# Placement of the last recurrent-state stores on the ScalarE queue, with conditional-expression statements and optional FFN weight splits rewritten

A Trainium2 kernel in raw Bass, reviewed for correctness before it was run.

## The reference

~~~python
import jax, jax.numpy as jnp
from jax import lax
import numpy as np
D_MODEL = 1024
BATCH = 1
SEQ = 1024
DEPTH = 2
DEC_BATCH = 8
DEC_SEQ = 1
PAST_LEN = 8192
PAGE_SIZE = 128
N_EVEN = (DEPTH + 1) // 2
N_ODD = DEPTH // 2
D_MIX = D_MODEL
D_HALF = D_MIX // 2
H_A = 4
DV_A = D_HALF // H_A
DK_A = DV_A // 2
GLA_RANK = 16
GLA_TAU = 16.0
H_B = 4
DV_B = D_HALF // H_B
DK_B = DV_B // 2
ROPE_BASE = 10000.0
H_C = 4
DK_C = D_HALF // H_C
DV_C = D_HALF // H_C
D_RG = D_HALF
RG_BLOCKS = 8
RG_BW = D_RG // RG_BLOCKS
RG_C = 8.0
CONV_W = 4
D_FF = (8 * D_MODEL + 3 * 256 - 1) // (3 * 256) * 256
CHUNK = 64
EPS = 1e-6
EVEN_SIZES = (H_A * DK_A, H_A * DK_A, H_A * DV_A, D_HALF, GLA_RANK,
              H_B * DK_B, H_B * DK_B, H_B * DV_B, D_HALF)
ODD_SIZES = (H_C * DK_C, H_C * DK_C, H_C * DV_C, H_C, H_C, H_C * DV_C, D_RG, D_RG)
D_IN_EVEN = sum(EVEN_SIZES)
D_IN_ODD = sum(ODD_SIZES)
kernel_name = "hybrid_gla_retnet_mlstm_rglru_step"
def _split_points(sizes):
    return [int(s) for s in np.cumsum(sizes)[:-1]]
def rmsnorm(x, g):
    xf = x.astype(jnp.float32)
    y = xf * lax.rsqrt(jnp.mean(xf * xf, axis=-1, keepdims=True) + EPS)
    return (y * g).astype(x.dtype)
def head_rmsnorm(o, g):
    B, L, H, d = o.shape
    of = o.astype(jnp.float32)
    y = of * lax.rsqrt(jnp.mean(of * of, axis=-1, keepdims=True) + EPS)
    return y.reshape(B, L, H * d) * g
def head_groupnorm(o, g):
    B, L, H, d = o.shape
    of = o.astype(jnp.float32)
    mu = jnp.mean(of, axis=-1, keepdims=True)
    c = of - mu
    y = c * lax.rsqrt(jnp.mean(c * c, axis=-1, keepdims=True) + EPS)
    return y.reshape(B, L, H * d) * g
def rope(x, pos):
    half = x.shape[-1] // 2
    inv = ROPE_BASE ** (-jnp.arange(half, dtype=jnp.float32) / half)
    ang = pos.astype(jnp.float32)[:, None] * inv[None, :]
    cos = jnp.cos(ang)[None, :, None, :]
    sin = jnp.sin(ang)[None, :, None, :]
    x1, x2 = x[..., :half], x[..., half:]
    return jnp.concatenate([x1 * cos - x2 * sin, x1 * sin + x2 * cos], axis=-1)
def chunk_len(L):
    return CHUNK if L % CHUNK == 0 else L
def to_chunks(t, c):
    B, L = t.shape[:2]
    return jnp.moveaxis(t.reshape(B, L // c, c, *t.shape[2:]), 1, 0)
def from_chunks(t):
    t = jnp.moveaxis(t, 0, 1)
    return t.reshape(t.shape[0], -1, *t.shape[3:])
def gla_scan(q, k, v, logf, S0):
    c = chunk_len(q.shape[1])
    causal = jnp.tril(jnp.ones((c, c), dtype=bool))
    def step(S, inp):
        qc, kc, vc, gc = inp
        b = jnp.cumsum(gc, axis=1)
        o_inter = jnp.einsum('bthk,bhkv->bthv', qc * jnp.exp(b), S)
        diff = b[:, :, None] - b[:, None, :]
        decay = jnp.exp(jnp.where(causal[None, :, :, None, None], diff, -jnp.inf))
        scores = jnp.einsum('bthk,bshk,btshk->bhts', qc, kc, decay)
        o_intra = jnp.einsum('bhts,bshv->bthv', scores, vc)
        b_last = b[:, -1]
        k_dec = kc * jnp.exp(b_last[:, None] - b)
        S_new = S * jnp.exp(b_last)[..., None] + jnp.einsum('bshk,bshv->bhkv', k_dec, vc)
        return S_new, o_inter + o_intra
    S, o = lax.scan(step, S0.astype(jnp.float32),
                    (to_chunks(q, c), to_chunks(k, c), to_chunks(v, c), to_chunks(logf, c)))
    return from_chunks(o), S.astype(S0.dtype)
def retention_scan(q, k, v, log_gamma, S0):
    c = chunk_len(q.shape[1])
    t = jnp.arange(c, dtype=jnp.float32)
    diff = t[:, None] - t[None, :]
    decay = jnp.where(diff[None] >= 0,
                      jnp.exp(jnp.maximum(diff, 0.0)[None] * log_gamma[:, None, None]), 0.0)
    q_dec = jnp.exp((t + 1.0)[:, None] * log_gamma[None, :])
    k_dec = jnp.exp((c - 1.0 - t)[:, None] * log_gamma[None, :])
    g_chunk = jnp.exp(c * log_gamma)
    def step(S, inp):
        qc, kc, vc = inp
        o_inter = jnp.einsum('bthk,bhkv->bthv', qc * q_dec[None, :, :, None], S)
        scores = jnp.einsum('bthk,bshk->bhts', qc, kc) * decay[None]
        o_intra = jnp.einsum('bhts,bshv->bthv', scores, vc)
        S_new = S * g_chunk[None, :, None, None] + jnp.einsum(
            'bshk,bshv->bhkv', kc * k_dec[None, :, :, None], vc)
        return S_new, o_inter + o_intra
    S, o = lax.scan(step, S0.astype(jnp.float32), (to_chunks(q, c), to_chunks(k, c), to_chunks(v, c)))
    return from_chunks(o), S.astype(S0.dtype)
def mlstm_scan(q, k, v, ig, logf, C0, n0, m0):
    c = chunk_len(q.shape[1])
    causal = jnp.tril(jnp.ones((c, c), dtype=bool))
    def step(carry, inp):
        C, n, m = carry
        qc, kc, vc, ic, fc = inp
        b = jnp.cumsum(fc, axis=1)
        a = ic - b
        m_t = jnp.maximum(b + m[:, None], b + lax.cummax(a, axis=1))
        w_state = jnp.exp(b + m[:, None] - m_t)
        logw = b[:, :, None] + a[:, None, :] - m_t[:, :, None]
        w_intra = jnp.exp(jnp.where(causal[None, :, :, None], logw, -jnp.inf))
        scores = jnp.einsum('bthk,bshk->btsh', qc, kc) * w_intra
        num = w_state[..., None] * jnp.einsum('bthk,bhkv->bthv', qc, C) + \
            jnp.einsum('btsh,bshv->bthv', scores, vc)
        den = w_state * jnp.einsum('bthk,bhk->bth', qc, n) + jnp.sum(scores, axis=2)
        h = num / jnp.maximum(jnp.abs(den), jnp.exp(-m_t))[..., None]
        m_last = m_t[:, -1]
        w_s_last = jnp.exp(b[:, -1] + m - m_last)
        w_k = jnp.exp(b[:, -1:] + a - m_last[:, None])
        kw = kc * w_k[..., None]
        C_new = C * w_s_last[..., None, None] + jnp.einsum('bshk,bshv->bhkv', kw, vc)
        n_new = n * w_s_last[..., None] + jnp.sum(kw, axis=1)
        return (C_new, n_new, m_last), h
    (C, n, m), h = lax.scan(
        step, (C0.astype(jnp.float32), n0.astype(jnp.float32), m0.astype(jnp.float32)),
        (to_chunks(q, c), to_chunks(k, c), to_chunks(v, c), to_chunks(ig, c), to_chunks(logf, c)))
    return from_chunks(h), C.astype(C0.dtype), n.astype(n0.dtype), m.astype(m0.dtype)
def causal_conv(x, buf, w, bias):
    L = x.shape[1]
    xp = jnp.concatenate([buf.astype(x.dtype), x], axis=1)
    y = bias + sum(xp[:, j:j + L] * w[j] for j in range(CONV_W))
    return y, xp[:, -(CONV_W - 1):]
def rglru(x, h0, w_r, b_r, w_i, b_i, lam):
    B, L, _ = x.shape
    xb = x.reshape(B, L, RG_BLOCKS, RG_BW)
    r = jax.nn.sigmoid(jnp.einsum('blnc,ncd->blnd', xb, w_r).reshape(B, L, D_RG) + b_r)
    i = jax.nn.sigmoid(jnp.einsum('blnc,ncd->blnd', xb, w_i).reshape(B, L, D_RG) + b_i)
    log_a = -RG_C * r * jax.nn.softplus(-lam)
    a = jnp.exp(log_a)
    u = jnp.sqrt(-jnp.expm1(2.0 * log_a)) * (i * x)
    def combine(e1, e2):
        a1, b1 = e1
        a2, b2 = e2
        return a1 * a2, a2 * b1 + b2
    A, Bc = lax.associative_scan(combine, (a, u), axis=1)
    h = A * h0.astype(jnp.float32)[:, None] + Bc
    return h, h[:, -1].astype(h0.dtype)
def retention_log_gamma():
    return jnp.log1p(-jnp.exp2(-5.0 - jnp.arange(H_B, dtype=jnp.float32)))
def mixer_even(h, pos, S_gla, S_ret, w_in, w_lr, b_lr, gn_gla, gn_ret, w_out):
    B, L, _ = h.shape
    proj = (h @ w_in).astype(jnp.float32)
    gq, gk, gv, gg, glr, rq, rk, rv, rg = jnp.split(proj, _split_points(EVEN_SIZES), axis=-1)
    q = gq.reshape(B, L, H_A, DK_A) * DK_A ** -0.5
    k = gk.reshape(B, L, H_A, DK_A)
    v = gv.reshape(B, L, H_A, DV_A)
    logf = (jax.nn.log_sigmoid(glr @ w_lr + b_lr) / GLA_TAU).reshape(B, L, H_A, DK_A)
    o_a, S_gla_new = gla_scan(q, k, v, logf, S_gla)
    o_a = head_rmsnorm(o_a, gn_gla) * jax.nn.silu(gg)
    q = rope(rq.reshape(B, L, H_B, DK_B), pos) * DK_B ** -0.5
    k = rope(rk.reshape(B, L, H_B, DK_B), pos)
    v = rv.reshape(B, L, H_B, DV_B)
    o_b, S_ret_new = retention_scan(q, k, v, retention_log_gamma(), S_ret)
    o_b = head_groupnorm(o_b, gn_ret) * jax.nn.silu(rg)
    out = jnp.concatenate([o_a, o_b], axis=-1).astype(h.dtype) @ w_out
    return out, S_gla_new, S_ret_new
def mixer_odd(h, C, n, m, h_rg, conv_buf, w_in, b_ig, b_fg, gn_ml, conv_w, conv_b,
              w_r, b_r, w_i, b_i, lam, w_out):
    B, L, _ = h.shape
    proj = (h @ w_in).astype(jnp.float32)
    mq, mk, mv, mi, mf, mo, rx, rgate = jnp.split(proj, _split_points(ODD_SIZES), axis=-1)
    q = mq.reshape(B, L, H_C, DK_C) * DK_C ** -0.5
    k = mk.reshape(B, L, H_C, DK_C)
    v = mv.reshape(B, L, H_C, DV_C)
    ig = mi + b_ig
    logf = jax.nn.log_sigmoid(mf + b_fg)
    o_c, C_new, n_new, m_new = mlstm_scan(q, k, v, ig, logf, C, n, m)
    o_c = head_rmsnorm(o_c, gn_ml) * jax.nn.sigmoid(mo)
    xc, conv_new = causal_conv(rx, conv_buf, conv_w, conv_b)
    o_d, h_new = rglru(xc, h_rg, w_r, b_r, w_i, b_i, lam)
    o_d = o_d * jax.nn.gelu(rgate, approximate=True)
    out = jnp.concatenate([o_c, o_d], axis=-1).astype(h.dtype) @ w_out
    return out, C_new, n_new, m_new, h_new, conv_new
def swiglu(h, w_up, w_down):
    g, u = jnp.split(h @ w_up, 2, axis=-1)
    return (jax.nn.silu(g) * u) @ w_down
def run_trunk(x, pos, s_gla, s_ret, s_C, s_n, s_m, s_h, s_conv, w):
    (norm_mix, norm_ffn, norm_final,
     even_w_in, even_w_lr, even_b_lr, even_gn_gla, even_gn_ret, even_w_out,
     odd_w_in, ml_b_i, ml_b_f, odd_gn_ml, rg_conv_w, rg_conv_b, rg_w_r, rg_b_r, rg_w_i, rg_b_i,
     rg_lam, odd_w_out, ffn_w_up, ffn_w_down) = w
    gla_l, ret_l, C_l, n_l, m_l, h_l, conv_l = [], [], [], [], [], [], []
    for layer in range(DEPTH):
        hn = rmsnorm(x, norm_mix[layer])
        if layer % 2 == 0:
            e = layer // 2
            mix, sg, sr = mixer_even(hn, pos, s_gla[e], s_ret[e], even_w_in[e], even_w_lr[e],
                                     even_b_lr[e], even_gn_gla[e], even_gn_ret[e], even_w_out[e])
            gla_l.append(sg)
            ret_l.append(sr)
        else:
            o = layer // 2
            mix, c_, n_, m_, h_, cv = mixer_odd(hn, s_C[o], s_n[o], s_m[o], s_h[o], s_conv[o],
                                                odd_w_in[o], ml_b_i[o], ml_b_f[o], odd_gn_ml[o],
                                                rg_conv_w[o], rg_conv_b[o], rg_w_r[o], rg_b_r[o],
                                                rg_w_i[o], rg_b_i[o], rg_lam[o], odd_w_out[o])
            C_l.append(c_)
            n_l.append(n_)
            m_l.append(m_)
            h_l.append(h_)
            conv_l.append(cv)
        x = x + mix
        x = x + swiglu(rmsnorm(x, norm_ffn[layer]), ffn_w_up[layer], ffn_w_down[layer])
    return (rmsnorm(x, norm_final), jnp.stack(gla_l), jnp.stack(ret_l), jnp.stack(C_l),
            jnp.stack(n_l), jnp.stack(m_l), jnp.stack(h_l), jnp.stack(conv_l))
def setup_inputs(seed: int = 0) -> dict:
    key = jax.random.key(seed)
    ks = iter(jax.random.split(key, 48))
    def nrm(shape, scale):
        return jax.random.normal(next(ks), shape, jnp.float32) * scale
    def gain(shape):
        return 1.0 + 0.05 * jax.random.normal(next(ks), shape, jnp.float32)
    a_rg = jax.random.uniform(next(ks), (N_ODD, D_RG), jnp.float32, minval=0.9, maxval=0.999)
    return {
        "x_prompt": nrm((BATCH, SEQ, D_MODEL), 1.0),
        "x_sample": nrm((DEC_BATCH, DEC_SEQ, D_MODEL), 1.0),
        "state_gla": nrm((N_EVEN, DEC_BATCH, H_A, DK_A, DV_A), 1.0),
        "state_ret": nrm((N_EVEN, DEC_BATCH, H_B, DK_B, DV_B), 1.0),
        "state_mlstm_C": nrm((N_ODD, DEC_BATCH, H_C, DK_C, DV_C), 1.0),
        "state_mlstm_n": nrm((N_ODD, DEC_BATCH, H_C, DK_C), 1.0),
        "state_mlstm_m": nrm((N_ODD, DEC_BATCH, H_C), 2.0),
        "state_rglru_h": nrm((N_ODD, DEC_BATCH, D_RG), 0.5),
        "state_rglru_conv": nrm((N_ODD, DEC_BATCH, CONV_W - 1, D_RG), 1.0),
        "norm_mix": gain((DEPTH, D_MODEL)),
        "norm_ffn": gain((DEPTH, D_MODEL)),
        "norm_final": gain((D_MODEL,)),
        "even_w_in": nrm((N_EVEN, D_MODEL, D_IN_EVEN), D_MODEL ** -0.5),
        "even_w_lr": nrm((N_EVEN, GLA_RANK, H_A * DK_A), GLA_RANK ** -0.5),
        "even_b_lr": nrm((N_EVEN, H_A * DK_A), 0.1),
        "even_gn_gla": gain((N_EVEN, D_HALF)),
        "even_gn_ret": gain((N_EVEN, D_HALF)),
        "even_w_out": nrm((N_EVEN, D_MIX, D_MODEL), D_MIX ** -0.5),
        "odd_w_in": nrm((N_ODD, D_MODEL, D_IN_ODD), D_MODEL ** -0.5),
        "ml_b_i": nrm((N_ODD, H_C), 0.1),
        "ml_b_f": jnp.linspace(3.0, 6.0, H_C, dtype=jnp.float32)[None, :] + nrm((N_ODD, H_C), 0.01),
        "odd_gn_ml": gain((N_ODD, D_HALF)),
        "rg_conv_w": nrm((N_ODD, CONV_W, D_RG), CONV_W ** -0.5),
        "rg_conv_b": nrm((N_ODD, D_RG), 0.02),
        "rg_w_r": nrm((N_ODD, RG_BLOCKS, RG_BW, RG_BW), RG_BW ** -0.5),
        "rg_b_r": nrm((N_ODD, D_RG), 0.1),
        "rg_w_i": nrm((N_ODD, RG_BLOCKS, RG_BW, RG_BW), RG_BW ** -0.5),
        "rg_b_i": nrm((N_ODD, D_RG), 0.1),
        "rg_lam": jnp.log(a_rg) - jnp.log1p(-a_rg),
        "odd_w_out": nrm((N_ODD, D_MIX, D_MODEL), D_MIX ** -0.5),
        "ffn_w_up": nrm((DEPTH, D_MODEL, 2 * D_FF), D_MODEL ** -0.5),
        "ffn_w_down": nrm((DEPTH, D_FF, D_MODEL), D_FF ** -0.5),
    }
def reference(x_prompt, x_sample, state_gla, state_ret, state_mlstm_C, state_mlstm_n,
              state_mlstm_m, state_rglru_h, state_rglru_conv,
              norm_mix, norm_ffn, norm_final,
              even_w_in, even_w_lr, even_b_lr, even_gn_gla, even_gn_ret, even_w_out,
              odd_w_in, ml_b_i, ml_b_f, odd_gn_ml, rg_conv_w, rg_conv_b, rg_w_r, rg_b_r,
              rg_w_i, rg_b_i, rg_lam, odd_w_out, ffn_w_up, ffn_w_down):
    w = (norm_mix, norm_ffn, norm_final,
         even_w_in, even_w_lr, even_b_lr, even_gn_gla, even_gn_ret, even_w_out,
         odd_w_in, ml_b_i, ml_b_f, odd_gn_ml, rg_conv_w, rg_conv_b, rg_w_r, rg_b_r,
         rg_w_i, rg_b_i, rg_lam, odd_w_out, ffn_w_up, ffn_w_down)
    Bp, Lp = x_prompt.shape[0], x_prompt.shape[1]
    dt = state_gla.dtype
    (y_p, gla_p, ret_p, C_p, n_p, m_p, h_p, conv_p) = run_trunk(
        x_prompt, jnp.arange(Lp, dtype=jnp.int32),
        jnp.zeros((N_EVEN, Bp, H_A, DK_A, DV_A), dt),
        jnp.zeros((N_EVEN, Bp, H_B, DK_B, DV_B), dt),
        jnp.zeros((N_ODD, Bp, H_C, DK_C, DV_C), dt),
        jnp.zeros((N_ODD, Bp, H_C, DK_C), dt),
        jnp.zeros((N_ODD, Bp, H_C), dt),
        jnp.zeros((N_ODD, Bp, D_RG), dt),
        jnp.zeros((N_ODD, Bp, CONV_W - 1, D_RG), dt),
        w)
    (y_s, gla_s, ret_s, C_s, n_s, m_s, h_s, conv_s) = run_trunk(
        x_sample, PAST_LEN + jnp.arange(x_sample.shape[1], dtype=jnp.int32),
        state_gla, state_ret, state_mlstm_C, state_mlstm_n, state_mlstm_m,
        state_rglru_h, state_rglru_conv, w)
    return (y_p, y_s, gla_p, ret_p, C_p, n_p, m_p, h_p, conv_p,
            gla_s, ret_s, C_s, n_s, m_s, h_s, conv_s)
_drawn_inputs = setup_inputs
def setup_inputs(seed=0):
    import zlib
    import numpy as np
    out = dict(_drawn_inputs(seed))
    spreads = {}
    factors = {'odd_gn_ml': 3.642, 'rg_b_r': 2.674}
    for name, (base, spread) in spreads.items():
        noise = np.random.default_rng([zlib.crc32(name.encode()), seed]).standard_normal(out[name].shape)
        drawn = base * np.exp(spread * noise) if base else spread * noise
        out[name] = __import__('jax').numpy.asarray(drawn.astype(out[name].dtype))
    for name, factor in factors.items():
        out[name] = (out[name] * factor).astype(out[name].dtype)
    return out
~~~

## The kernel before

This version passed the check below.

Parts that the change does not touch are left out, as marked.

~~~python
from contextlib import ExitStack
import numpy as np
import concourse.bass as bass
from concourse import mybir
F32 = mybir.dt.float32
F32R = mybir.dt.float32r
ALU = mybir.AluOpType
ACT = mybir.ActivationFunctionType
P = 128
D = 1024
KT = D // P
TP = 1024
NS = 8
GS = 4
NT = TP + NS
NCH = 3
CW = NT // NCH
C = 64
NC = TP // C
REF = C // 2 - 1
DFF = 2816
NF = DFF // P
NG = NF // 2
EPS = 1e-6
TAU = 16.0
HD = 128
DK = 64
SCALE_O = DK ** -0.5
SCALE_M = 128 ** -0.5
RG_C = 8.0
BIG = 1e30
B_IN, B_GATE, B_OUT, B_FFN = 0, 16, 24, 32
NB = B_FFN + 3 * NF
UE = dict(small=0, in0=1, z=3, in2=5, rot=11, in8=15, mean=23, gate=27, out=43, ffn=51)
UO = dict(small=0, in0=2, rg=18, gate=26, gate_rg=34, out=38, ffn=46)
N_FFN_UNITS = 2 * NF + NG * KT
U_LAYER = (0, UE["ffn"] + N_FFN_UNITS)
PC = {}
# ... lines 39 to 46 left out
NPC = _columns()
CC_ID, CC_ONE, NCC = 0, 128, 256
CE_MASK, CE_PERM, CE_EQ, CE_EK, CE_F, CE_FS, NCE = 0, 512, 640, 768, 896, 928, 944
CO_SEL, CO_CAP, NCO = 0, 512, 768
class Count:
# ... lines 52 to 61 left out
    def v(self):
        return self.c if self.i is None or not self.m else self.i * self.m + self.c
def wait(eng, sem, n):
    if isinstance(n, Count):
        if n.i is None or not n.m:
            if n.c > 0:
                eng.wait_ge(sem, n.c)
# ... lines 69 to 73 left out
def build(nc, a, o):
    ctx = ExitStack()
    with ctx:
# ... lines 77 to 86 left out
        ROW = 4 * NT
# ... lines 88 to 107 left out
        T = [at(f"T{i}", [P, NT], F32, treg + i * ROW) for i in range(6)]
# ... lines 109 to 124 left out
        S = at("S", [P, 512], F32, treg + 2 * ROW)
# ... lines 126 to 131 left out
        FT = at("FT", [P, 64], F32, sreg + 4096)
# ... lines 133 to 135 left out
        SB = [at(f"SB{s}", [P, 512], F32, treg + 2048 * s) for s in range(GS)]
        KM = [at(f"KM{s}", [P, 512], F32, treg + 3 * ROW + 2048 * s) for s in range(GS)]
        VtS = at("VtS", [P, 1024], F32, dreg)
        KtS = at("KtS", [P, 512], F32, dreg + 8192)
        R = at("R", [P, 4 * TP], F32, dreg)
        LI, LF, BB, MM, AA = (at(n, [P, NT], F32, treg + i * ROW) for i, n in enumerate(("LI", "LF", "BB", "MM", "AA")))
# ... lines 142 to 175 left out
        ps = ctx.enter_context(nc.psum_tensor("ps", [P, 8, 512], F32))
        def sem(name):
            return ctx.enter_context(nc.semaphore(name))
# ... lines 179 to 189 left out
        s_sq_ok = sem("sq_ok")
        s_acc_ok = sem("acc_ok")
        s_nrm_mm = sem("nrm_mm")
        s_nrm_ev = sem("nrm_ev")
# ... lines 194 to 230 left out
        s_gact_ok = sem("gact_ok")
        s_gmul_ok = sem("gmul_ok")
        s_mh_ok = sem("mh_ok")
        s_ml_ok = sem("ml_ok")
# ... lines 235 to 344 left out
        def _(pe):
# ... lines 346 to 389 left out
            def norm_sum(n):
                pe.wait_ge(s_acc_ok, 8 * (n + 1))
                for c in range(NCH):
                    wait(pe, s_nrm_ev, 3 * n + c - 1)
# ... lines 394 to 428 left out
            VT = ps[:, 0:2, :].rearrange("p a b -> p (a b)")
            KTb, SC, OB = ps[:, 2, :], ps[:, 3, :], ps[:, 4, :]
            KV = ps[:, 5:7, :].rearrange("p a b -> p (a b)")
# ... lines 432 to 510 left out
            def scan_odd():
                u0, U = layer_units(1)
                pe.wait_ge(s_unit_evac, u0 + U["rg"])
                BC = ps[:, 0:2, :].rearrange("p a b -> p (a b)")
# ... lines 515 to 658 left out
                                    e = (hid + k) * NT + c * CW
                                    mm = pe.matmul(bank[:, c, :], wt[:, w], src[:, e:e + CW], start=first, stop=last)
                        mm.then_inc(s_unit_done, 1)
                g0 = NG * L
                up(Count(ffn_up_unit(L, 0)), Count(ffn_block(L, 0)), True)
                with pe.Fori(0, (NG - 1) // 2) as i:
                    for h in range(2):
                        up(Count(ffn_up_unit(L, 1 + h), 24, i), Count(ffn_block(L, 1 + h), 12, i))
                        down(Count(ffn_down_unit(L, h), 24, i), Count(ffn_block(L, 1 + h) + 4, 12, i), 2 * h,
                             Count(g0 + h, 2, i))
                down(Count(ffn_down_unit(L, NG - 1)), Count(ffn_block(L, NG - 1) + 6), 0, Count(g0 + NG - 1))
            pe.wait_ge(s_const_in, 32)
            pe.wait_ge(s_ft_in, 80)
            in_even()
            scan_even()
            sample_even()
            gates(0)
            out_proj(0)
            ffn(0)
            in_odd()
            scan_odd()
            sample_odd()
            rglru()
            gates(1)
            out_proj(1)
            ffn(1)
            norm_sum(4)
        @block.scalar
        def _(act):
            def split_hi(n, slot, gi, free):
                if gi is not None:
                    wait(act, s_gained, gi + 1)
                else:
                    act.wait_ge(s_raw1 if n.c % 2 else s_raw0, (n.half() + 1).times(16).v)
                if free is not None:
                    wait(act, s_unit_done, free + 1)
                act.activation(slot[:], wraw[n.c % 2][:], ACT.Copy).then_inc(s_whi_ok, 1)
            def residual_tiles(n, src, first=0, last=KT):
                for m in range(first, last):
                    residual_tile(n, Count(m), src(m), m)
            def residual_tile(n, m, src, k):
                wait(act, s_res_ready, m + (8 * n + 1))
                if n < 4:
                    act.activation(tile2(xh, m), src, ACT.Copy).then_inc(s_xhi_ok, 1)
                wait(act, s_acc_ok, m + (8 * n - 1)) if (n or k > 1) else None
                act.activation(T[3 + k % 2][:], src, ACT.Square).then_inc(s_sq_ok, 1)
            def norm_root(n):
                act.wait_ge(s_nrm_ev, 3 * n + 3)
                act.activation(rs[:], rs[:], ACT.Sqrt).then_inc(s_nrm_sqrt, 1)
            def in_split(L, j, i=None, step=0):
                n = Count(NB * L + j + 2, step, i)
                gi = Count(gained_before(L, j + 2), step, i)
                split_hi(n, whu[n.c % 2], gi, Count(unit_of_in(L, j), step, i))
            def small_hi(k):
                act.wait_ge(s_sm_gain, k)
                act.activation(smh[:], sm_raw[:], ACT.Copy).then_inc(s_sm_hi, 1)
            def in_even():
                act.dma_start(ce[:], a["ce"]).then_inc(s_ft_in, 16)
                act.dma_start(wlr[0:16, :], a["wlr"]).then_inc(s_ft_in, 16)
                act.dma_start(cosT[:], a["cosT"]).then_inc(s_ft_in, 16)
                act.dma_start(sinT[:], a["sinT"]).then_inc(s_ft_in, 16)
                act.dma_start(sm_raw[:], a["wsm"][0]).then_inc(s_ft_in, 16)
                small_hi(1)
                for j in range(2):
                    split_hi(Count(j), whu[j], Count(j), None)
                residual_tiles(0, lambda m: tile2(y, m))
                norm_root(0)
                for j in range(2):
                    in_split(0, j)
                for j in range(2):
                    act.wait_ge(s_lf_abs, j + 1)
                    act.activation(tile2(lns, j), tile2(lns, j), ACT.Exp, scale=-1.0)
                act.drain()
                for j in range(2):
                    act.activation(tile2(lns, j), tile2(lns, j), ACT.Ln, bias=1.0).then_inc(s_lf_ln, 1)
                act.wait_ge(s_fs_exp, 2)
                act.activation(FT[:, 0:32], ft1[:], ACT.Exp, scale=1.0 / TAU)
                fs = Bt[:].rearrange("p (j t) -> p j t", j=2)[:, :, TP:NT]
                act.activation(FsT[:, 0:16].rearrange("p (j b) -> p j b", j=2), fs, ACT.Exp,
                               scale=1.0 / TAU).then_inc(s_ft_exp, 1)
                with act.Fori(0, 3) as i:
                    for h in range(2):
                        in_split(0, 2 + h, i, 2)
                with act.Fori(0, 4) as i:
                    for h in range(2):
                        in_split(0, 8 + h, i, 2)
            def scan_even():
                def stage(c, p, n):
                    bt = Bt[:].rearrange("p (j t) -> p j t", j=2)[:, :, bass.ds(n.times(C).v, C)]
# ... lines 748 to 809 left out
                    if b == GS - 1:
                        load_after_store(b)
                for p in range(GS):
                    act.wait_ge(state_out[p], 16 * (before + NS // GS))
                act.wait_ge(s_store_ok, 16 if L == 0 else 16 * 4)
            def gates(L):
                n_it = 4 if L == 0 else 2
                u0, U = layer_units(L)
                act.wait_ge(s_soev_ok, NS // GS * (L + 1))
                if L == 0:
                    act.wait_ge(s_cm_ok, 1)
                def gate_split(j, step, i, units):
                    gi = Count(gained_before(L, B_GATE + j + 2), step, i)
                    n = Count(NB * L + B_GATE + j + 2, step, i)
                    split_hi(n, whu[n.c % 2], gi, Count(unit_of_gate(L, j), units, i))
                def squares(i, j):
                    for h in range(2):
                        late = 2 if L == 1 and j == 2 else 0
                        wait(act, s_unit_done, Count(u0 + U["gate"] + 2 * j + h - 3 + late, 4, i))
                        act.activation(T[h][:], tile2(mix, Count(j + h, 2, i)), ACT.Square).then_inc(s_gsq_ok, 1)
                def body(i, j, split):
                    t0 = Count(0, 2, i) if i is not None else Count(j)
                    for h in range(2):
                        t = t0 + h
                        wait(act, s_gv_ok, t + (8 * L + 1))
                        act.activation(T[2 + h][:], T[2 + h][:], ACT.Sqrt).then_inc(s_gsqrt_ok, 1)
                    if j + 2 < (8 if L == 0 else 4):
                        squares(i, j + 2)
                    for h in range(2):
                        split(h)
                    for h in range(2):
                        gate_act(t0 + h, h, ACT.Silu if L == 0 else ACT.Sigmoid)
                    for h in range(2):
                        gate_hi(t0 + h)
                def gate_act(t, h, func):
                    wait(act, s_gt_ok, t + (8 * L + 1))
                    act.activation(T[4 + h][:], T[4 + h][:], func).then_inc(s_gact_ok, 1)
                def gate_hi(t):
                    wait(act, s_gmul_ok, t + (8 * L + 1))
                    act.activation(tile2(mixh, t), tile2(mix, t), ACT.Copy).then_inc(s_mh_ok, 1)
                def out_split(j):
                    n = Count(NB * L + B_OUT + j)
                    split_hi(n, whu[n.c % 2], None, Count(unit_of_gate(L, 6 + j)))
                squares(None, 0)
                if L == 0:
                    with act.Fori(0, 3) as i:
                        body(i, 0, lambda h: gate_split(h, 2, i, 4))
                    body(None, 6, out_split)
                else:
                    body(None, 0, lambda h: gate_split(h, 0, None, 0))
                    body(None, 2, lambda h: gate_split(2 + h, 0, None, 0))
                    for j in (4, 6):
                        for h in range(2):
                            gate_split(4 + h, 0, None, 0) if j == 4 else out_split(h)
                        for h in range(2):
                            gate_act(Count(j + h), h, ACT.Gelu_apprx_tanh)
                        for h in range(2):
                            gate_hi(Count(j + h))
            def out_proj(L):
                n1 = 2 * L + 1
                def step(j, split, jc, k):
                    split()
                    residual_tile(n1, jc, T[k % 3][:], k)
                for j in range(KT):
                    def split(j=j):
                        if j < 6:
                            n = Count(NB * L + B_OUT + j + 2)
                            split_hi(n, whu[n.c % 2], None, Count(unit_of_out(L, j)))
                        else:
                            n = Count(NB * L + B_FFN + j - 6)
                            split_hi(n, whu[n.c % 2], Count(gained_before(L, B_FFN + j - 6)),
                                     Count(unit_of_out(L, j)))
                    step(j, split, Count(j), j)
                norm_root(n1)
            def ffn(L):
                g0 = NF * L
                def ffn_split(pos, n, gi, up_u):
                    kind, k = slot_of_ffn(pos)
                    dst = slot_tensors(kind, k)[0]
                    if pos < 2:
                        free = up_u + (-8 - 2 + pos)
                    elif pos < 4:
                        free = up_u + (pos - 2)
                    else:
                        free = up_u + (-1)
                    split_hi(n, dst, gi, free)
                def hidden(t, h, hslot):
                    wait(act, s_hg_ok, t + 1)
                    act.activation(T[h][:], T[h][:], ACT.Silu).then_inc(s_hs_ok, 1)
                def hidden_hi(t, hslot, free):
                    wait(act, s_hm_ok, t + 1)
                    if free is not None:
                        wait(act, s_unit_done, free)
                    act.activation(hidh[:, hslot * NT:(hslot + 1) * NT], T[4][:], ACT.Copy).then_inc(s_hh_ok, 1)
                def pair(g, hs, splits, free):
                    t = g.times(2)
                    splits[0]()
                    splits[1]()
                    hidden(t, 0, hs)
                    hidden_hi(t, hs, free)
                    splits[2]()
                    splits[3]()
                    hidden(t + 1, 1, hs + 1)
                    hidden_hi(t + 1, hs + 1, free)
                    splits[4]() if splits[4] else None
                    splits[5]() if splits[5] else None
                gp = NG * L
                def mk_split(pos, g, gi_c, step=0, i=None):
                    n = Count(ffn_block(L, g) + pos, step, i)
                    gi = Count(gained_before(L, ffn_block(L, g) + pos - NB * L), step // 6 * 4, i) if pos < 4 else None
                    up_u = Count(ffn_up_unit(L, g), step * 2, i)
                    return lambda: ffn_split(pos, n, gi, up_u)
                def first_split(pos):
                    n = Count(ffn_block(L, 0) + pos)
                    return lambda: split_hi(n, whu[pos % 2], Count(gained_before(L, B_FFN + pos)),
                                            Count(ffn_up_unit(L, 0) + pos - 2))
                def next_first(pos):
                    n = Count(ffn_block(L, 1) + pos)
                    return lambda: split_hi(n, whu[pos], Count(gained_before(L, B_FFN + 4 + pos)),
                                            Count(ffn_up_unit(L, 0) + 2 + pos))
                if L == 0:
                    small_prepare()
                pair(Count(gp), 0, [first_split(2), first_split(3), next_first(0), next_first(1), None, None], None)
                with act.Fori(0, (NG - 1) // 2 - 1) as i:
                    for h in range(2):
                        g = 1 + h
                        fr = Count(ffn_down_unit(L, 0) - 12 + 12 * h + 8, 24, i)
                        pair(Count(gp + g, 2, i), 2 * (g % 2),
                             [mk_split(2, g, 0, 12, i), mk_split(3, g, 0, 12, i), mk_split(4, g, 0, 12, i),
                              mk_split(5, g, 0, 12, i), mk_split(0, g + 1, 0, 12, i), mk_split(1, g + 1, 0, 12, i)],
                             fr)
                g = NG - 2
                pair(Count(gp + g), 2 * (g % 2),
                     [mk_split(2, g, 0), mk_split(3, g, 0), mk_split(4, g, 0), mk_split(5, g, 0),
                      mk_split(0, g + 1, 0), mk_split(1, g + 1, 0)], Count(ffn_down_unit(L, g - 2) + 8))
                g = NG - 1
                def last_down(k):
                    n = Count(ffn_block(L, g) + 6 + k)
                    return lambda: split_hi(n, whd[k], None, Count(ffn_down_unit(L, g - 1) + 7))
                pair(Count(gp + g), 2 * (g % 2),
                     [mk_split(2, g, 0), mk_split(3, g, 0), mk_split(4, g, 0), mk_split(5, g, 0),
                      last_down(0), last_down(1)], Count(ffn_down_unit(L, g - 2) + 8))
                if L == 0:
                    small_hi(2)
                    for j in range(2):
                        n = Count(NB + j)
                        split_hi(n, whu[j], Count(gained_before(1, j)), Count(ffn_up_unit(0, NG - 1) + 2 + j))
            def small_prepare():
                act.dma_start(sm_raw[:], a["wsm"][1]).then_inc(s_sm_in, 16)
                act.dma_start(co[:], a["co"]).then_inc(s_odd_in, 16)
                act.dma_start(m0[0:4, :], a["m0"]).then_inc(s_odd_in, 16)
                act.dma_start(nin[:], a["n0"]).then_inc(s_odd_in, 16)
            def residual_end(L):
                n = 2 * L + 2
                residual_tiles(n, lambda m: tile2(y, m))
                norm_root(n)
            def in_odd():
                act.wait_ge(s_row_a, 1)
                act.activation(BB[0:4, :], BB[0:4, :], ACT.Exp, scale=-1.0)
                act.drain()
                act.activation(BB[0:4, :], BB[0:4, :], ACT.Ln, bias=1.0).then_inc(s_row_b, 1)
                in_split(1, 0)
                act.wait_ge(s_row_b, 2)
                r = R4(R, 4)
                act.activation(r[:, :, 1:4, :], r[:, :, 1:4, :], ACT.Exp)
                act.activation(rsm[0:4, 0:24], rsm[0:4, 0:24], ACT.Exp).then_inc(s_row_d, 1)
                in_split(1, 1)
# ... lines 977 to 988 left out
                    act.activation(mv[p][:].rearrange("p (h t) -> p h t", h=4), view(mix, 0, n),
                                   ACT.Copy).then_inc(s_mv_ok, 1)
                def weights(c, p):
                    wait(act, s_arg_ok, c + 1)
                    act.activation(mdd[p][0:C, :], mdd[p][0:C, :], ACT.Exp).then_inc(s_d_ok, 1)
                    wait(act, s_sc_ok, c + (NC + 1))
                    wait(act, s_o_ok, c + (NC - 1))
                    act.activation(mvt[p][0:C, :], ps[0:C, 2, :], ACT.Copy).then_inc(s_vt_ok, 1)
                act.wait_ge(s_z_ok, 3)
                for c in range(2):
                    stage(Count(c), c, Count(c))
                weights(Count(0), 0)
                with act.Fori(0, NC // 2 - 1) as i:
                    for h in range(2):
                        stage(Count(2 + h, 2, i), h, Count(2 + h, 2, i))
                        weights(Count(1 + h, 2, i), 1 - h)
                weights(Count(NC - 1), 1)
                act.wait_ge(s_st_ok, 2 * NC + 2)
                act.dma_start(o["st_odd"], Cs[:]).then_inc(s_store_ok, 16)
                act.dma_start(o["n_p"], nst[:]).then_inc(s_store_ok, 16)
                act.dma_start(o["m_all"], ms[0:4, 0:9]).then_inc(s_store_ok, 16)
            def rglru():
                act.drain()
                act.wait_ge(s_soev_ok, 2 * NS // GS)
                act.wait_ge(s_samp_tok, 2)
                act.wait_ge(s_rg_cl, 1)
                act.activation(cl[:, 0:4], cl[:, 0:4], ACT.Exp, scale=-1.0)
                act.drain()
                act.activation(cl[:, 0:4], cl[:, 0:4], ACT.Ln, bias=1.0).then_inc(s_rg_sp, 1)
                for j in range(4):
                    act.wait_ge(s_rg_t, 2 * j + 1)
                    act.activation(T[j][:], T[j][:], ACT.Sigmoid)
                    act.wait_ge(s_rg_t, 2 * j + 2)
                    act.activation(tile2(qk, 4 + j), tile2(qk, 4 + j), ACT.Sigmoid).then_inc(s_rg_s, 1)
                act.drain()
                act.wait_ge(s_rg_cl, 2)
                for j in range(4):
                    act.activation(tile2(mix, 4 + j), T[j][:], ACT.Tanh, scale=cl[:, 8 + j:9 + j]).then_inc(s_rg_th, 1)
                    act.drain()
                    act.activation(T[j][:], T[j][:], ACT.Exp, scale=cl[:, 4 + j:5 + j]).then_inc(s_rg_a, 1)
                for j in range(4):
                    act.wait_ge(s_rg_rat, j + 1)
                    act.activation(tile2(mix, 4 + j), tile2(mix, 4 + j), ACT.Sqrt).then_inc(s_rg_sq, 1)
                act.wait_ge(s_rg_ix, 1)
                act.dma_start(o["h_all"], hout[:]).then_inc(s_store_ok, 16)
                act.dma_start(o["cv_p"], cvp[:]).then_inc(s_store_ok, 16)
                act.dma_start(o["cv_s"], cvs[:]).then_inc(s_store_ok, 16)
                act.dma_start(o["cv_in"], cvi[:]).then_inc(s_store_ok, 16)
                act.dma_start(o["n_s"], nin[:]).then_inc(s_store_ok, 16)
            def final():
                for m in range(KT):
                    act.wait_ge(s_fin_ok, m + 1)
                    act.dma_start(o["yT"][:, m, :], tile2(y, m)).then_inc(s_x_fin, 16)
                act.wait_ge(s_x_fin, 16 * KT)
            in_even()
            scan_even()
            sample_states(0)
            gates(0)
            out_proj(0)
            ffn(0)
            residual_end(0)
            in_odd()
            scan_odd()
            sample_states(1)
            rglru()
            gates(1)
            out_proj(1)
            act.wait_ge(s_store_ok, 16 * 9)
            ffn(1)
            residual_end(1)
            final()
        @block.gpsimd
        def _(pool):
            def gain(n, name):
                pool.wait_ge(s_raw1 if n.c % 2 else s_raw0, (n.half() + 1).times(16).v)
                w = wraw[n.c % 2][:].rearrange("p (k m) -> p k m", k=KT)
                g = bcast(par[:, PC[name]:PC[name] + KT], P)
                pool.tensor_tensor(w, w, g, ALU.mult).then_inc(s_gained, 1)
            def split_lo(n, slot):
                wait(pool, s_whi_ok, n + 1)
                hi, lo = slot
                pool.tensor_tensor(lo[:], wraw[n.c % 2][:], hi[:].bitcast(F32), ALU.subtract).then_inc(s_wlo_ok, 1)
            def both(n, name, slot):
                if name:
                    gain(n, name)
                split_lo(n, slot)
            def u_slot(n):
                return whu[n.c % 2], wlu[n.c % 2]
            def small_parts(k, name, sem_, value):
# ... lines 1078 to 1082 left out
            def squares(n, first=0, last=KT):
                wait(pool, s_nrm_mm, 3 * n)
                for m in range(first, last):
                    pool.drain()
                    pool.wait_ge(s_sq_ok, 8 * n + m + 1)
                    if m == 0:
                        pool.tensor_copy(T[5][:], T[3][:]).then_inc(s_acc_ok, 1)
                    else:
                        pool.tensor_tensor(T[5][:], T[5][:], T[3 + m % 2][:], ALU.add).then_inc(s_acc_ok, 1)
            def in_even():
                pool.wait_ge(s_const_in, 32)
# ... lines 1094 to 1143 left out
            def gates(L):
                def mul(t, h):
                    wait(pool, s_gact_ok, t + (8 * L + 1))
                    pool.tensor_tensor(tile2(mix, t), tile2(mix, t), T[4 + h][:], ALU.mult).then_inc(s_gmul_ok, 1)
                def lo(t):
                    pool.drain()
                    wait(pool, s_mh_ok, t + (8 * L + 1))
                    pool.tensor_tensor(tile2(mixl, t), tile2(mix, t), tile2(mixh, t).bitcast(F32),
                                       ALU.subtract).then_inc(s_ml_ok, 1)
                def pair(i, j, split):
                    t0 = Count(0, 2, i) if i is not None else Count(j)
                    for h in range(2):
                        split(h)
                    for h in range(2):
                        if j < 4 or L == 0:
                            wait(pool, s_gn_ok, t0 + (8 * L + h + 1))
                        else:
# ... lines 1161 to 1165 left out
                if L == 0:
                    with pool.Fori(0, 3) as i:
                        def sp_(h):
                            n = Count(B_GATE + 2 + h, 2, i)
                            both(n, g, u_slot(n))
                        pair(i, 0, sp_)
                    js = (6,)
                else:
                    js = (0, 2, 4, 6)
                for j in js:
                    def sp_(h, j=j):
                        n = Count(NB * L + B_GATE + j + 2 + h)
                        both(n, g if j < 6 else None, u_slot(n))
                    pair(None, j, sp_)
            def out_proj(L):
                for j in range(KT):
# ... lines 1182 to 1184 left out
            def ffn(L):
# ... lines 1186 to 1193 left out
                def blocks(n, poss):
                    for pos, nn in zip(poss, n):
                        both(nn, g if pos < 4 else None, slot_tensors(*slot_of_ffn(pos)))
                gp = NG * L
                hidden(Count(2 * gp), 0)
                n1 = Count(ffn_block(L, 1))
                blocks([n1, n1 + 1], (0, 1))
                hidden(Count(2 * gp + 1), 1)
                def pair(n, t, n_next, tail):
                    blocks([n + 2, n + 3], (2, 3))
                    hidden(t, 0)
# ... lines 1205 to 1207 left out
                with pool.Fori(0, (NG - 1) // 2 - 1) as i:
                    for h in range(2):
                        n = Count(ffn_block(L, 1 + h), 12, i)
                        pair(n, Count(2 * (gp + 1 + h), 4, i), n + 6, (0, 1))
                for gg in (NG - 2, NG - 1):
                    n = Count(ffn_block(L, gg))
                    pair(n, Count(2 * (gp + gg)), n + 6, (0, 1) if gg == NG - 2 else (4, 5))
                if L == 0:
                    small_parts(2, "gmix1", s_sm_in, 16)
# ... lines 1217 to 1235 left out
        def _(v):
# ... lines 1237 to 1252 left out
            def in_even():
# ... lines 1254 to 1260 left out
                v.tensor_tensor(tile3(glr, 0, p=16), bank3(0, 16), rs[0:16, :].rearrange("p (c w) -> p c w", c=NCH),
                                ALU.mult).then_inc(s_unit_evac, 1)
                v.wait_ge(s_acc_ok, 8)
                for j in range(2):
                    evac_mul(Count(unit_of_in(0, j)), tile3(qk, j))
# ... lines 1266 to 1391 left out
            def gates(L):
                u0, U = layer_units(L)
                if L == 0:
# ... lines 1395 to 1400 left out
                    v.sem_inc(s_cm_ok, 1)
                def pair(i, j):
                    t0 = Count(0, 2, i) if i is not None else Count(j)
                    base = Count(u0 + U["gate"] + 2 * j + (2 if L == 1 and j == 0 else 0), 4, i)
# ... lines 1405 to 1418 left out
                    if not (L == 1 and j == 0):
                        for h in range(2):
                            gate(L, base + (2 + h), t0 + h, h)
                pair(None, 0)
                if L == 0:
                    for j in (2, 4, 6):
                        pair(None, j)
                else:
                    pair(None, 2)
                    for j in range(4, 8):
                        gate(L, Count(u0 + U["gate_rg"] + j - 4), Count(j), j % 2)
# ... lines 1430 to 1447 left out
            def ffn(L):
# ... lines 1449 to 1459 left out
                def down(u, last=False, late=None):
# ... lines 1461 to 1471 left out
                    v.drain()
                gp = NG * L
                def pair(t, up_u, hs, down_u):
                    hidden(t, up_u, 0)
                    hidden_lo(t, hs)
# ... lines 1477 to 1479 left out
                    else:
                        down(down_u, late=lambda: hidden_lo(t + 1, hs + 1))
                v.wait_ge(s_acc_ok, 8 * (2 * L + 2))
                for m in range(KT):
                    v.tensor_tensor(tile2(y, m), tile2(xh, m).bitcast(F32), tile2(xl, m).bitcast(F32), ALU.add)
                pair(Count(2 * gp), Count(ffn_up_unit(L, 0)), 0, None)
                with v.Fori(0, (NG - 1) // 2) as i:
                    for h in range(2):
                        g = 1 + h
                        pair(Count(2 * (gp + g), 4, i), Count(ffn_up_unit(L, g), 24, i), 2 * (g % 2),
                             Count(ffn_down_unit(L, h), 24, i))
                down(Count(ffn_down_unit(L, NG - 1)), True)
# ... lines 1492 to 1593 left out
                    out = mix[:].rearrange("p (h t) -> p h t", h=8)[:, 0:4, bass.ds(n.times(C).v, C)]
                    v.tensor_tensor(out, ps[:, 5, 0:256].rearrange("p (h t) -> p h t", h=4), h3(mem[p]),
                                    ALU.mult).then_inc(s_oev_ok, 1)
                def step(c, p):
                    weights(c + 1, 1 - p, c + 1)
                    state(c, p)
                    scores(c + 1, 1 - p)
                    outputs(c, p, c)
                weights(Count(0), 0, Count(0))
                scores(Count(0), 0)
                step(Count(0), 0)
                with v.Fori(0, NC // 2 - 1) as i:
                    for h in range(2):
                        step(Count(1 + h, 2, i), 1 - h)
                state(Count(NC - 1), 1)
                outputs(Count(NC - 1), 1, Count(NC - 1))
            def sample_odd():
                qk3 = qk[:].rearrange("p (h t) -> p h t", h=8)
                v.drain()
                v.wait_ge(s_bsm_mm, 1)
                src = ps[:, 3, 0:96].rearrange("p (h k b) -> p h k b", h=4, k=3)
                v.tensor_copy(bs[:].rearrange("p (h k b) -> p h k b", h=4, k=3), src)
                v.drain()
                b4 = bs[:].rearrange("p (h k b) -> p h k b", h=4, k=3)
                h3 = lambda t: t[:].rearrange("p (h b) -> p h b", h=4)
                v.tensor_tensor(h3(kws), qk3[:, 4:8, TP:NT], b4[:, :, 1, :], ALU.mult)
                v.tensor_tensor(h3(nin), h3(nin), b4[:, :, 0, :], ALU.mult)
                v.tensor_scalar(qsm[:].rearrange("p (b h) -> p h b", b=NS), qk3[:, 0:4, TP:NT], SCALE_M, None, ALU.mult)
                v.drain()
                v.tensor_tensor(nin[:], nin[:], kws[:], ALU.add)
                v.drain()
                v.tensor_tensor(h3(qnm), h3(nin), qsm[:].rearrange("p (b h) -> p h b", b=NS), ALU.mult).then_inc(s_qn_ok, 1)
                v.wait_ge(s_den_ok, 1)
                dn = ps[:, 7, 0:32].rearrange("p (h b) -> p h b", h=4)
                v.scalar_tensor_tensor(h3(rsmp), dn, -1.0, b4[:, :, 2, :], ALU.mult, ALU.max)
                v.drain()
                v.tensor_tensor(h3(rsmp), dn, h3(rsmp), ALU.max)
                v.drain()
                v.reciprocal(rsmp[:], rsmp[:])
                v.wait_ge(s_samp_tr, 2)
                v.tensor_copy(VtS[0:NS, 0:512], ps[0:NS, 0, :])
                v.tensor_copy(KtS[0:NS, :], ps[0:NS, 2, :]).then_inc(s_samp_tok, 1)
                sample_loop(1, 1)
            def gate(L, u, t, h):
                wait(v, s_gmul_ok, t + (8 * L - 1)) if (L or t.c > 1) else None
                evac_mul(u, tile3(T[4 + h], 0))
                v.drain()
                v.sem_inc(s_gt_ok, 1)
            def rglru():
                u0, U = layer_units(1)
                lam = par[:, PC["lam"]:PC["lam"] + 4]
                v.scalar_tensor_tensor(cl[:, 0:4], lam, -1.0, lam, ALU.mult, ALU.max)
                v.tensor_scalar(cl[:, 4:8], lam, -1.0, 0.0, ALU.mult, ALU.max)
                v.drain()
                v.sem_inc(s_rg_cl, 1)
                v.wait_ge(s_rg_sp, 1)
                v.tensor_tensor(cl[:, 0:4], cl[:, 0:4], cl[:, 4:8], ALU.add)
                v.drain()
                v.tensor_scalar(cl[:, 4:8], cl[:, 0:4], -RG_C, None, ALU.mult)
                v.tensor_scalar(cl[:, 8:12], cl[:, 0:4], RG_C, None, ALU.mult)
                v.drain()
                v.sem_inc(s_rg_cl, 1)
                v.wait_ge(s_rgstate_in, 32)
                x3 = mix[:].rearrange("p (h t) -> p h t", h=8)
                v.tensor_copy(cvp[:].rearrange("p (j t) -> p j t", j=4), x3[:, 4:8, TP - 3:TP])
                v.tensor_copy(cvs[:].rearrange("p (j t) -> p j t", j=4), x3[:, 4:8, TP:NT])
                def conv(j):
                    x, t = (4 + j) * NT, j * NT
                    tap = lambda k: par[:, PC["cw"] + 4 * j + k:PC["cw"] + 4 * j + k + 1]
                    v.tensor_scalar(tile2(qk, j), tile2(mix, 4 + j), tap(3), pcol("cb", j), ALU.mult, ALU.add)
                    for k in (1, 2, 3):
                        v.drain()
                        v.scalar_tensor_tensor(qk[:, t + k:t + TP], mix[:, x:x + TP - k], tap(3 - k),
                                               qk[:, t + k:t + TP], ALU.mult, ALU.add)
                        last = v.scalar_tensor_tensor(qk[:, t + TP:t + NT], cvi[:, (j * 3 + 3 - k) * NS:(j * 3 + 4 - k) * NS],
                                                      tap(3 - k), qk[:, t + TP:t + NT], ALU.mult, ALU.add)
                    last.then_inc(s_xc_ok, 1)
                def gate_in(j):
                    for g, dst in ((0, tile3(T[j], 0)), (1, tile3(qk, 4 + j))):
                        u = u0 + U["rg"] + 2 * j + g
                        v.wait_ge(s_unit_done, u + 1)
                        v.tensor_scalar(dst, bank3(u % 2), pcol("br" if g == 0 else "bi", j), None,
                                        ALU.add).then_inc(s_unit_evac, 1)
                        v.drain()
                        v.sem_inc(s_rg_t, 1)
                conv(0)
                for j in range(4):
                    if j < 3:
                        conv(j + 1)
# ... lines 1683 to 1731 left out
def _constants():
# ... lines 1733 to 1738 left out
    ce[0:C, CE_MASK:CE_MASK + 512] = np.tile((sidx <= tidx).astype(f), (1, 8))
# ... lines 1740 to 1759 left out
    co[0:C, CO_CAP:CO_CAP + 256] = np.tile(np.where(sidx <= tidx, 0.0, -BIG).astype(f), (1, 4))
# ... lines 1761 to 1764 left out
    cosT = np.tile(np.cos(ang).astype(f), (4, 1))
    sinT = np.tile(np.sin(ang).astype(f), (4, 1))
# ... lines 1767 to 1838 left out
_OUTS = dict(yT=(P, KT, NT), st_even=(P, 512), ss_even=(NS, P, 512), st_odd=(P, 512), ss_odd=(NS, P, 512),
             n_p=(P, 4), n_s=(P, 32), m_all=(4, 9), h_all=(P, 36), cv_p=(P, 12), cv_s=(P, 32), cv_in=(P, 96))
def kernel(**inputs):
# ... lines 1842 to 1846 left out
    a = {k[3:]: nc.dram_tensor(k, x.shape, F32, kind="ExternalInput").ap() for k, x in arrays.items()}
    o = {k: nc.dram_tensor(f"out_{k}", shape, F32, kind="ExternalOutput").ap() for k, shape in _OUTS.items()}
# ... lines 1849 to 1872 left out
~~~

## The change

The five DMAs that write out the RG-LRU state, the convolution buffers and the sample normaliser move out of the end of `rglru` into a helper, `store_states`. `gates(1)` issues that helper after its first two Square activations, so ScalarE starts the gate-normalisation chain before it spends sequencer time on DMA issue. The completion wait before `ffn(1)` stays where it was. Conditional expressions used as statements become plain `if` statements, and the FFN `pair` takes a split list of variable length in place of `None` placeholders.

~~~diff
--- before.py
+++ after.py
@@ -699,9 +699,10 @@
             def residual_tile(n, m, src, k):
                 wait(act, s_res_ready, m + (8 * n + 1))
                 if n < 4:
                     act.activation(tile2(xh, m), src, ACT.Copy).then_inc(s_xhi_ok, 1)
-                wait(act, s_acc_ok, m + (8 * n - 1)) if (n or k > 1) else None
+                if n or k > 1:
+                    wait(act, s_acc_ok, m + (8 * n - 1))
                 act.activation(T[3 + k % 2][:], src, ACT.Square).then_inc(s_sq_ok, 1)
             def norm_root(n):
                 act.wait_ge(s_nrm_ev, 3 * n + 3)
                 act.activation(rs[:], rs[:], ACT.Sqrt).then_inc(s_nrm_sqrt, 1)
@@ -850,8 +851,10 @@
                 def out_split(j):
                     n = Count(NB * L + B_OUT + j)
                     split_hi(n, whu[n.c % 2], None, Count(unit_of_gate(L, 6 + j)))
                 squares(None, 0)
+                if L == 1:
+                    store_states()
                 if L == 0:
                     with act.Fori(0, 3) as i:
                         body(i, 0, lambda h: gate_split(h, 2, i, 4))
                     body(None, 6, out_split)
@@ -910,10 +913,10 @@
                     splits[2]()
                     splits[3]()
                     hidden(t + 1, 1, hs + 1)
                     hidden_hi(t + 1, hs + 1, free)
-                    splits[4]() if splits[4] else None
-                    splits[5]() if splits[5] else None
+                    for split in splits[4:]:
+                        split()
                 gp = NG * L
                 def mk_split(pos, g, gi_c, step=0, i=None):
                     n = Count(ffn_block(L, g) + pos, step, i)
                     gi = Count(gained_before(L, ffn_block(L, g) + pos - NB * L), step // 6 * 4, i) if pos < 4 else None
@@ -928,9 +931,9 @@
                     return lambda: split_hi(n, whu[pos], Count(gained_before(L, B_FFN + 4 + pos)),
                                             Count(ffn_up_unit(L, 0) + 2 + pos))
                 if L == 0:
                     small_prepare()
-                pair(Count(gp), 0, [first_split(2), first_split(3), next_first(0), next_first(1), None, None], None)
+                pair(Count(gp), 0, [first_split(2), first_split(3), next_first(0), next_first(1)], None)
                 with act.Fori(0, (NG - 1) // 2 - 1) as i:
                     for h in range(2):
                         g = 1 + h
                         fr = Count(ffn_down_unit(L, 0) - 12 + 12 * h + 8, 24, i)
@@ -1029,8 +1032,9 @@
                 for j in range(4):
                     act.wait_ge(s_rg_rat, j + 1)
                     act.activation(tile2(mix, 4 + j), tile2(mix, 4 + j), ACT.Sqrt).then_inc(s_rg_sq, 1)
                 act.wait_ge(s_rg_ix, 1)
+            def store_states():
                 act.dma_start(o["h_all"], hout[:]).then_inc(s_store_ok, 16)
                 act.dma_start(o["cv_p"], cvp[:]).then_inc(s_store_ok, 16)
                 act.dma_start(o["cv_s"], cvs[:]).then_inc(s_store_ok, 16)
                 act.dma_start(o["cv_in"], cvi[:]).then_inc(s_store_ok, 16)
@@ -1634,9 +1638,10 @@
                 v.tensor_copy(VtS[0:NS, 0:512], ps[0:NS, 0, :])
                 v.tensor_copy(KtS[0:NS, :], ps[0:NS, 2, :]).then_inc(s_samp_tok, 1)
                 sample_loop(1, 1)
             def gate(L, u, t, h):
-                wait(v, s_gmul_ok, t + (8 * L - 1)) if (L or t.c > 1) else None
+                if L or t.c > 1:
+                    wait(v, s_gmul_ok, t + (8 * L - 1))
                 evac_mul(u, tile3(T[4 + h], 0))
                 v.drain()
                 v.sem_inc(s_gt_ok, 1)
             def rglru():
~~~

## The check

The check is the build for the chip, then a run in the instruction-level simulator with its race detector on. The run must end, and the outputs must be finite and agree with the reference within bounds. The ways it can end:

A. it passes
B. a data race: two accesses to the same memory (SBUF, PSUM or DRAM) that nothing orders, a PSUM bank conflict among them
C. a semaphore race: a wait that different increments can meet, or an increment or clear that is not ordered with a wait and can change what the wait sees
D. deadlock or hang: instructions wait on each other for ever, whether the build finds the cycle, the simulator stops, or the run times out
E. NaN or inf turns up in an output or on the way
F. wrong values: finite, but they differ from the reference by more than the check allows
G. a read of memory that was never written or still holds another tile's data, or an access out of bounds
H. the build refuses the kernel: no space, an operand or instruction that the hardware rules do not allow, or a check of the builder such as low-precision accumulation
I. the chip stops the program with an error

## The review, before the run

**Moved stores, data ready.** The DMAs read `hout`, `cvp`, `cvs`, `cvi` and `nin`. The old code issued them straight after `act.wait_ge(s_rg_ix, 1)`. That wait is still the last line of `rglru`, and ScalarE calls `rglru()` and then `gates(1)`. Every producer ordered before the old issue point is therefore ordered before the new one. ScalarE does not write these buffers in the lines shown, so the sequencer running ahead of the datapath does not matter.

**Moved stores, buffer reuse.** A DMA read is known to be finished only through `s_store_ok`. `act.wait_ge(s_store_ok, 16 * 9)` still stands between `out_proj(1)` and `ffn(1)`. Any engine write that overwrites these buffers had to be ordered behind that semaphore already, because issuing a DMA does not order a later engine write. ScalarE now runs only two operations ahead of the stores that used to follow them: `act.activation(T[h][:], tile2(mix, ...), ACT.Square)` for `T[0]` and `T[1]`. If a stored buffer lay in those rows, the old version would have had an unordered DMA read against that write, and it passed. Later writes to `mixh`, `T[2..5]` and `whu` had the same lack of order against the old stores.

**Counts on `s_store_ok`.** The even scan contributes 1 store, as the wait for 16 in `sample_states(0)` implies. `scan_odd` contributes 3, so `sample_states(1)` waits for 64. `store_states` contributes 5, which makes 9 × 16 = 144. It runs once, because the call is under `if L == 1` and outside any `Fori`. The 64 wait still comes before these five are issued, so they cannot meet it early.

**Deadlock.** The stores now sit behind the waits at the head of `gates(1)` and in `squares(None, 0)`.
- The `s_soev_ok` wait is for 2 × 2 = 4, which `rglru` already waited for.
- With `u0` = 51 + 44 + 88 = 183 and `U["gate"]` = 26, the two `s_unit_done` waits are for 206 and 207.
- The RG units run from 201 to 208. ScalarE has already seen `s_rg_t` reach 8, and `gate_in` raises that only after `v.wait_ge(s_unit_done, u + 1)`, up to 209.

Both unit waits are already met, so the stores hang on nothing new. Even an unseen engine waiting for 144 could not close a cycle through them.

**`T[0]` and `T[1]` reuse.** The Squares overwrite rows that held the RG-LRU decay. They now start sooner in time, but the synchronising wait before them is still `s_rg_ix`. The old DMA issues added no ordering edge, so nothing was lost.

**Python scope.** `gates` names `store_states`, which is defined later in the same ScalarE function. All calls come after all definitions, so the closure resolves. `gates(0)` does not call it.

**FFN split list.** The first `pair` now passes four lambdas, so `splits[4:]` is empty and the two `None` entries did nothing before. The looped pair and the last two pairs pass six real lambdas each. These run in order at the same place, after `hidden_hi(t + 1, ...)`. The increments of `s_whi_ok` are unchanged.

**Rewritten conditions.** `if n or k > 1` in `residual_tile` and `if L or t.c > 1` in VectorE's `gate` guard the same waits with the same thresholds.

**Shapes, layouts, numerics.** No operand, dtype, PSUM bank or arithmetic changed. The DRAM outputs and SBUF sources of the five DMAs are the same.

**Least trusted place.** The addresses of the five stored buffers and the increment of `s_rg_ix` are in lines not shown. The move leans on the earlier version having been ordered by semaphores and not by luck of timing. A buffer aliased with something written in the gate phase would be the only way to fail, and the old placement would have been exposed to it as well.

Chances: A 95%, B 2.5%, C 0.5%, D 0.7%, E 0.1%, F 0.6%, G 0.3%, H 0.2%, I 0.1%.

Forecast: A

## The result

The version passed the check.

## Which parts matter

Each of these was run through the same check:

- the change without its part at lines 703 to 703 (from `wait(act, s_acc_ok, m + (8 * n - 1)) if (n or k > 1) else None`) of the kernel before: passed the check
- the change without its part at lines 854 to 854 (from `if L == 0:`) of the kernel before: deadlocked ("DeadlockException: Deadlock detected! / simulate(): machine quiescent with 9 timeline(s) still parked — deadlock: /   core 0 I-197: parked on SemWait { wait: SyncWait { sync_type: semaphore, id: 103, ant_name: Some("whi_ok"), wait_mode: sem_ge_reg, wait_value: None, wait_reg: Some("SP_tmp_194") }, receive_overhead_ns: 0 }")
- the change without its part at lines 1638 to 1638 (from `wait(v, s_gmul_ok, t + (8 * L - 1)) if (L or t.c > 1) else None`) of the kernel before: passed the check

## Why

**The moved call is what closes the count.** `s_store_ok` has to reach 144 before `act.wait_ge(s_store_ok, 16 * 9)`, which stands between `out_proj(1)` and `ffn(1)`. The threshold of 16 in `sample_states(0)` matches one store from the even scan. `scan_odd` issues three, which gives the 64 that `sample_states(1)` waits for, and `store_states` issues five more. That makes 9 × 16 = 144.

**The run without the part at line 854 decides this point.** Without `if L == 1:` and `store_states()`, the helper is defined but never called, so `s_store_ok` stops at 64. In ScalarE's code order the wait for 144 comes after the last split of `out_proj(1)` and before the first split of `ffn(1)`. That last split has `n` = 98 + 32 + 1 = 131, so `s_whi_ok` can be at most 132 while ScalarE stands there.

The message shows SP "parked on SemWait" for `whi_ok`, with the value held in a register. SP therefore waits for a ScalarE split, and ScalarE, which would do the splits of `ffn(1)`, cannot pass its own wait. ScalarE's own parked line and SP's value are not printed, so this link is read from the code.

**Exactly one call.** `gates` runs for both layers, and the guard admits only the second. A call in `gates(0)` as well would read `hout` and the convolution buffers long before `rglru` and would raise `s_store_ok` too early for the later waits (not run). A call inside a `Fori` would also spoil the count (not run).

**Data ready.** `act.wait_ge(s_rg_ix, 1)` remains the last line of `rglru`. ScalarE runs `rglru()` and then `gates(1)`, so every write ordered before the old issue point is ordered before the new one.

**No new cycle.** Between the old place and the new one ScalarE meets an `s_soev_ok` wait for 4, already met in `rglru`. It then meets two `s_unit_done` waits. With `u0` = 183 and `U["gate"]` = 26 these are for 206 and 207. `gate_in` raises `s_rg_t` only after `v.wait_ge(s_unit_done, u + 1)`, up to 209, and ScalarE has already waited for `s_rg_t` to reach 8.

**Buffers after the stores.** A DMA's reads are known to be done only through `s_store_ok`, whose wait is unmoved. The two Squares that now precede the stores write `T[0]` and `T[1]`. They followed the issue before, with no completion wait between, so an overlap with a stored buffer would already have been unordered. The pass with the race detector on agrees.

**The rewrites.** `if n or k > 1:` and `if L or t.c > 1:` guard the same waits with the same thresholds. Putting either old form back also passed, so neither matters to the result. The list form `for split in splits[4:]:` drops only the two `None` entries of the first `pair`. It was not run apart from the rest.

**Not settled.** The addresses of the five stored buffers and the increment of `s_rg_ix` are in lines left out. No timing is shown, so whether the move saves anything is open.

## On a chip

The simulator pass leaves open whether the later issue gains any time on a chip; nothing shown measures that. For correctness, the Trainium skill's page on DMA says an intermediate value of a semaphore shared by several DMAs does not show which of them has landed. By the lines shown, with the even scan's one store inferred from the threshold of 16, the waits for 64 and 144 each equal everything issued on `s_store_ok` up to that point.

## The review in hindsight

The forecast was right. The step that decided it was the count "which makes 9 × 16 = 144", together with "It runs once, because the call is under `if L == 1` and outside any `Fori`". The run without that call deadlocked, which confirms that the wait depends on it. The arithmetic for 206 and 207 against 209 closed another way the kernel could have hung.

One sentence is worded backwards. The phrase "two operations ahead of the stores that used to follow them" reads as if the stores once followed the Squares. In the old code the Squares followed the stores. The argument built on it, that an overlap would already have been unordered in the old version, is correct.

## What to carry to other kernels

When DMA issues move into a helper, add up every increment of their completion semaphore and check that the helper is called exactly once before the wait for the total. Here the definition without its call left 64 against 144, and the run ended in deadlock with another engine's wait in the message. Then check each wait that now stands ahead of the issues, with numbers, against what that engine has already waited for.
